# PSUM ring used by the RWKV value transposes, alongside the V projection and the side flows

A Trainium2 kernel in Tile, reviewed for correctness before it was run.

## The reference

~~~python
import math
import jax, jax.numpy as jnp
from jax import lax
import numpy as np
D_MODEL = 1024
BATCH = 1
SEQ = 512
DEPTH = 1
HEAD_DIM = 64
RWKV_HEADS = 8
ATTN_HEADS = 8
RWKV_WIDTH = RWKV_HEADS * HEAD_DIM
ATTN_WIDTH = ATTN_HEADS * HEAD_DIM
D_MIX = RWKV_WIDTH + ATTN_WIDTH
DECAY_RANK = 64
ICLR_RANK = 64
MOBA_BLOCK = 256
MOBA_TOPK = 3
Q_CHUNK = 32
RMS_EPS = 1e-6
GN_EPS = 64e-5
NEG = -1e30
N_RWKV_COLS = 3 * RWKV_WIDTH + DECAY_RANK + ICLR_RANK
N_ATTN_COLS = 3 * ATTN_WIDTH
D_IN_PROJ = N_RWKV_COLS + N_ATTN_COLS + D_MIX
RWKV_SPLITS = (RWKV_WIDTH, 2 * RWKV_WIDTH, 3 * RWKV_WIDTH, 3 * RWKV_WIDTH + DECAY_RANK)
kernel_name = "hymba_rwkv7_moba_alibi_sandwich"
def rms_norm(x, g):
    xf = x.astype(jnp.float32)
    y = xf * lax.rsqrt(jnp.mean(xf * xf, axis=-1, keepdims=True) + RMS_EPS)
    return (y * g.astype(jnp.float32)).astype(x.dtype)
def _rwkv7_step(S, inp):
    r_t, w_t, k_t, v_t, a_t, b_t = inp
    Sa = jnp.einsum('bhij,bhj->bhi', S, a_t)
    S = S * w_t[:, :, None, :] + Sa[..., None] * b_t[:, :, None, :] + v_t[..., None] * k_t[:, :, None, :]
    y = jnp.einsum('bhij,bhj->bhi', S, r_t)
    return S, y
def rwkv7_time_mix(p, mu, w0, w2, a0, a2, k_k, k_a, r_k, lnx_w, lnx_b):
    B, T, _ = p.shape
    H, N = RWKV_HEADS, HEAD_DIM
    f32 = jnp.float32
    p_prev = jnp.pad(p, ((0, 0), (1, 0), (0, 0)))[:, :T]
    p = p + (p_prev - p) * mu
    r, k, v, wd, ad = jnp.split(p, RWKV_SPLITS, axis=-1)
    w = -jax.nn.softplus(-(w0 + jnp.tanh(wd) @ w2)) - 0.5
    decay = jnp.exp(-jnp.exp(w.astype(f32)))
    a = jax.nn.sigmoid(a0 + ad @ a2)
    kk = (k * k_k).astype(f32).reshape(B, T, H, N)
    kk = kk / jnp.maximum(jnp.linalg.norm(kk, axis=-1, keepdims=True), 1e-12)
    k = k * (1 + (a - 1) * k_a)
    heads = lambda z: z.astype(f32).reshape(B, T, H, N)
    r_h, k_h, v_h, w_h, a_h = heads(r), heads(k), heads(v), heads(decay), heads(a)
    vec_a = -kk
    vec_b = kk * a_h
    tm = lambda z: jnp.moveaxis(z, 1, 0)
    S0 = jnp.zeros((B, H, N, N), f32)
    _, y = lax.scan(_rwkv7_step, S0, (tm(r_h), tm(w_h), tm(k_h), tm(v_h), tm(vec_a), tm(vec_b)))
    y = jnp.moveaxis(y, 0, 1)
    mean = jnp.mean(y, axis=-1, keepdims=True)
    var = jnp.mean(jnp.square(y - mean), axis=-1, keepdims=True)
    y = (y - mean) * lax.rsqrt(var + GN_EPS)
    y = y.reshape(B, T, H * N) * lnx_w.astype(f32) + lnx_b.astype(f32)
    bonus = jnp.sum(r_h * k_h * r_k.astype(f32), axis=-1, keepdims=True) * v_h
    y = y + bonus.reshape(B, T, H * N)
    return y.astype(p.dtype)
def moba_attention(q, k, v):
    B, T, _ = q.shape
    H, Dh, BS = ATTN_HEADS, HEAD_DIM, MOBA_BLOCK
    f32 = jnp.float32
    nb = -(-T // BS)
    tp = nb * BS
    topk = min(MOBA_TOPK, nb)
    C = Q_CHUNK
    nc = T // C
    q = q.reshape(B, T, H, Dh).transpose(0, 2, 1, 3) * (Dh ** -0.5)
    to_heads = lambda z: jnp.pad(z.reshape(B, T, H, Dh).transpose(0, 2, 1, 3),
                                 ((0, 0), (0, 0), (0, tp - T), (0, 0)))
    kp, vp = to_heads(k), to_heads(v)
    kb = kp.reshape(B, H, nb, BS, Dh)
    vb = vp.reshape(B, H, nb, BS, Dh)
    k_mean = jnp.mean(kb.astype(f32), axis=3)
    t_pos = jnp.arange(T)
    q_blk = t_pos // BS
    gate = jnp.einsum('bhtd,bhnd->bhtn', q.astype(f32), k_mean)
    past = jnp.arange(nb)[None, :] < q_blk[:, None]
    gate = jnp.where(past, gate, NEG)
    _, sel = lax.top_k(gate, topk)
    slopes = 2.0 ** (-8.0 * jnp.arange(1, H + 1, dtype=f32) / H)
    q_c = q.reshape(B, H, nc, C, Dh).transpose(2, 0, 1, 3, 4)
    sel_c = sel.reshape(B, H, nc, C, topk).transpose(2, 0, 1, 3, 4)
    b_ix = jnp.arange(B)[:, None, None, None]
    h_ix = jnp.arange(H)[None, :, None, None]
    def chunk(args):
        qc, sc, ci = args
        t = ci * C + jnp.arange(C)
        ob = (ci * C) // BS
        k_sel = kb[b_ix, h_ix, sc]
        v_sel = vb[b_ix, h_ix, sc]
        s_sel = sc[..., None] * BS + jnp.arange(BS)
        lg_sel = jnp.einsum('bhcd,bhcksd->bhcks', qc, k_sel).astype(f32)
        lg_sel = lg_sel - slopes[None, :, None, None, None] * (t[:, None, None] - s_sel).astype(f32)
        valid = jnp.arange(topk)[None, :] < (t // BS)[:, None]
        lg_sel = jnp.where(valid[:, :, None], lg_sel, NEG)
        k_own = lax.dynamic_slice_in_dim(kp, ob * BS, BS, axis=2)
        v_own = lax.dynamic_slice_in_dim(vp, ob * BS, BS, axis=2)
        s_own = ob * BS + jnp.arange(BS)
        lg_own = jnp.einsum('bhcd,bhsd->bhcs', qc, k_own).astype(f32)
        lg_own = lg_own - slopes[:, None, None] * (t[:, None] - s_own[None, :]).astype(f32)
        lg_own = jnp.where(s_own[None, :] <= t[:, None], lg_own, NEG)
        logits = jnp.concatenate([lg_sel.reshape(B, H, C, topk * BS), lg_own], axis=-1)
        prob = jax.nn.softmax(logits, axis=-1)
        p_sel = prob[..., :topk * BS].reshape(B, H, C, topk, BS).astype(vb.dtype)
        p_own = prob[..., topk * BS:].astype(vb.dtype)
        return (jnp.einsum('bhcks,bhcksd->bhcd', p_sel, v_sel)
                + jnp.einsum('bhcs,bhsd->bhcd', p_own, v_own))
    o = lax.map(chunk, (q_c, sel_c, jnp.arange(nc)))
    return o.transpose(1, 0, 3, 2, 4).reshape(B, T, H * Dh)
def setup_inputs(seed: int = 0) -> dict:
    key = jax.random.key(seed)
    ks = jax.random.split(key, 16)
    L, D = DEPTH, D_MODEL
    nrm = jax.random.normal
    return {
        "x": nrm(ks[0], (BATCH, SEQ, D), jnp.float32),
        "g_pre": 1.0 + 0.05 * nrm(ks[1], (L, D), jnp.float32),
        "w_in": nrm(ks[2], (L, D, D_IN_PROJ), jnp.float32) * D ** -0.5,
        "tshift_mu": jax.random.uniform(ks[3], (L, N_RWKV_COLS), jnp.float32),
        "w0": jax.random.uniform(ks[4], (L, RWKV_WIDTH), jnp.float32, -6.0, 1.0),
        "w2": nrm(ks[5], (L, DECAY_RANK, RWKV_WIDTH), jnp.float32) * 0.5 * DECAY_RANK ** -0.5,
        "a0": 0.1 * nrm(ks[6], (L, RWKV_WIDTH), jnp.float32),
        "a2": nrm(ks[7], (L, ICLR_RANK, RWKV_WIDTH), jnp.float32) * 0.5 * ICLR_RANK ** -0.5,
        "k_k": 0.85 + 0.05 * nrm(ks[8], (L, RWKV_WIDTH), jnp.float32),
        "k_a": 1.0 + 0.05 * nrm(ks[9], (L, RWKV_WIDTH), jnp.float32),
        "r_k": 0.1 * nrm(ks[10], (L, RWKV_HEADS, HEAD_DIM), jnp.float32),
        "lnx_w": 1.0 + 0.05 * nrm(ks[11], (L, RWKV_WIDTH), jnp.float32),
        "lnx_b": 0.02 * nrm(ks[12], (L, RWKV_WIDTH), jnp.float32),
        "w_out": nrm(ks[13], (L, D_MIX, D), jnp.float32) * D_MIX ** -0.5,
        "g_post": 1.0 + 0.05 * nrm(ks[14], (L, D), jnp.float32),
    }
def reference(x, g_pre, w_in, tshift_mu, w0, w2, a0, a2, k_k, k_a, r_k, lnx_w, lnx_b, w_out, g_post):
    for l in range(DEPTH):
        h = rms_norm(x, g_pre[l])
        proj = h @ w_in[l]
        p_rwkv = proj[..., :N_RWKV_COLS]
        p_attn = proj[..., N_RWKV_COLS:N_RWKV_COLS + N_ATTN_COLS]
        gates = proj[..., N_RWKV_COLS + N_ATTN_COLS:]
        y_r = rwkv7_time_mix(p_rwkv, tshift_mu[l], w0[l], w2[l], a0[l], a2[l],
                             k_k[l], k_a[l], r_k[l], lnx_w[l], lnx_b[l])
        q, k, v = jnp.split(p_attn, 3, axis=-1)
        y_a = moba_attention(q, k, v)
        y = jnp.concatenate([y_r, y_a], axis=-1) * jax.nn.silu(gates)
        o = y @ w_out[l]
        x = x + rms_norm(o, g_post[l])
    return x
_drawn_inputs = setup_inputs
def setup_inputs(seed=0):
    import zlib
    import numpy as np
    out = dict(_drawn_inputs(seed))
    spreads = {}
    factors = {'w2': 3.408, 'lnx_b': 4.393}
    for name, (base, spread) in spreads.items():
        noise = np.random.default_rng([zlib.crc32(name.encode()), seed]).standard_normal(out[name].shape)
        drawn = base * np.exp(spread * noise) if base else spread * noise
        out[name] = __import__('jax').numpy.asarray(drawn.astype(out[name].dtype))
    for name, factor in factors.items():
        out[name] = (out[name] * factor).astype(out[name].dtype)
    return out
~~~

## The kernel before

This version deadlocked:

~~~text
DeadlockException: Deadlock detected!
Tile UV_r_2438 (needed by I-2442, InstMemset from kernel.py::575) is waiting for a slot of tag 'UV' of pool 'big' (bufs=1); all of that tag's slots are held by UV_f_389.
Tile whi_1327 (needed by I-1329, InstActivation from kernel.py::64) is waiting for a slot of tag 'whi' (without tag= or offset=, a tile's tag is its name) of pool 'wp' (bufs=3); all of that tag's slots are held by whi_1228, whi_1271, whi_1295.
Tile ps_r_1305 (needed by I-1306, InstMatmult from kernel.py::72) is waiting for a slot of tag 'r' of pool 'pm' (bufs=1); all of that tag's slots are held by ps_r_1268.
Tile wraw_1397 (needed by I-1398, InstDMACopy from kernel.py::109) is waiting for a slot of tag 'wraw' (without tag= or offset=, a tile's tag is its name) of pool 'wp' (bufs=3); all of that tag's slots are held by wraw_1325, wraw_1349, wraw_1373.
Tile BQ_r_3255 (needed by I-3259, InstMemset from kernel.py::575) is waiting for a slot of tag 'BQ' of pool 'big' (bufs=1); all of that tag's slots are held by BQ_r_1765.
If the tiles on a line above must be live at the same time, raise bufs= for their tag or give some of them another tag.
  line 831, in kernel: with _tile.TileContext(nc) as tc:
~~~

~~~python
import math
from contextlib import ExitStack, nullcontext
import concourse.bass as bass
import concourse.tile as tile
from concourse import mybir
from concourse.masks import make_identity
from concourse._compat import with_exitstack
F32 = mybir.dt.float32
F32R = mybir.dt.float32r
I32 = mybir.dt.int32
AF = mybir.ActivationFunctionType
ALU = mybir.AluOpType
AX = mybir.AxisListType
PSUM = bass.MemoryType.PSUM
DRAM = bass.MemoryType.DRAM
T = 512
D = 1024
HD = 64
C = 64
NCH = T // C
NP = 4
NH = 8
KT = D // 128
NB = T // 128
RMS_EPS = 1e-6
GN_EPS = 64e-5
NEG = -1e30
HALF_DECAY = 0.5 * math.exp(-0.5)
MU, W0, A0, KK, KA, LNW, LNB, RK, GP = 0, 13, 17, 21, 25, 29, 33, 37, 41
NPRM = 49
T_BUFS, AT_BUFS = 7, 3
PS = {"p": 2, "s": 3, "c": 2, "r": 1}
WARM = 9
PLAN = "k1 r1 k2 r2 k3 r3 v1 v2 v3 V q0 c0 G4 G5 q1 c1 G6 G7 q2 c2 G0 G1 q3 c3 G2 G3"
MM = 232.0
@with_exitstack
def hybrid_layer(ctx, tc, x, xt, params, ranks, w_in, w_v, w_out, g_post, out):
    nc = tc.nc
    cst = ctx.enter_context(tc.tile_pool(name="cst", bufs=1))
    big = ctx.enter_context(tc.tile_pool(name="big", bufs=1))
    wp = ctx.enter_context(tc.tile_pool(name="wp", bufs=3))
    tp = ctx.enter_context(tc.tile_pool(name="tp", bufs=1))
    sm = ctx.enter_context(tc.tile_pool(name="sm", bufs=2))
    dr = ctx.enter_context(tc.tile_pool(name="dr", bufs=1, space=DRAM))
    pm = ctx.enter_context(tc.tile_pool(name="pm", bufs=2, space=PSUM))
    taken = {}
    def kept(pool, dims, dt, tag, name, bufs):
        t = pool.tile([128, *dims], dt, tag=tag, name=name, bufs=bufs)
        taken.setdefault((id(pool), tag), []).append(t.tensor.name)
        return t
    def slot(tag, *dims, dt=F32):
        return big.tile([128, *dims], dt, tag=tag, name=f"{tag}_{'r' if dt is F32R else 'f'}")
    def ring(tag, bufs, *dims, dt=F32):
        return kept(tp, dims, dt, tag, tag, bufs)
    def t2(*dims):
        return ring("t", T_BUFS, *(dims or (T,)))
    def at(*dims):
        return ring("at", AT_BUFS, *(dims or (T,)))
    def mps(tag="c"):
        return kept(pm, (512,), F32, tag, "ps_" + tag, PS[tag])
    def small(name, *shape, bufs=2):
        return sm.tile([128, *shape], F32, name=name, tag=name, bufs=bufs)
    def acp(out, in_, scale=1.0):
        nc.scalar.activation(out, in_, AF.Copy, scale=scale)
    def vcp(out, in_):
        nc.vector.tensor_copy(out, in_)
    def flat(m):
        return m.rearrange("p a b -> p (a b)")
    def mm(*args, **kw):
        return tc.keep_in_program_order(nc.tensor.matmul(*args, **kw))
    def tr(out, in_):
        return tc.keep_in_program_order(nc.tensor.transpose(out, in_, ident))
    clock, flows = [0.0], []
    def begin(gen):
        ns, wait = next(gen)
        clock[0] += ns
        flows.append([clock[0] + wait, gen])
    def side(limit):
        n = 0
        for f in list(flows):
            while n < limit and f in flows and f[0] <= clock[0]:
                try:
                    ns, wait = next(f[1])
                except StopIteration:
                    flows.remove(f)
                    break
                clock[0] += ns
                f[0] = clock[0] + wait
                n += ns > 0
    def stream(gen, limit=3):
        for ns in gen:
            clock[0] += ns
            side(limit)
    def drain(done=lambda: not flows):
        while not done():
            clock[0] = max(clock[0], min(f[0] for f in flows))
            side(1)
    def load_w(src):
        raw = wp.tile([128, 512], F32, tag="wraw", name="wraw")
        nc.sync.dma_start(raw, src)
        return raw
    xr = [slot(n, 4, T) for n in ("AR1", "BT1")]
    prm = cst.tile([128, NPRM], F32, name="prm")
    nc.sync.dma_start(prm, params)
    wr = [slot(n, 4, T) for n in ("BT0", "BQ")]
    wh, wl = ([slot(f"Am{i + j}", 4, T, dt=F32R) for j in (0, 2)] for i in range(2))
    def load_v(k):
        raw = wp.tile([128, 512], F32, tag="wraw", name="wraw")
        nc.sync.dma_start(raw.rearrange("p (i c) -> p i c", i=2),
                          w_v[:, k // 2, :, 256 * (k % 2):256 * (k % 2) + 256].rearrange("i p c -> p i c"))
        return raw
    def load_x(k):
        nc.sync.dma_start(xr[k // 4][:, k % 4, :], xt[128 * k:128 * k + 128, :])
    def load_first(j, g, c0=0, c1=512):
        for i, n in enumerate(((12, 4), (0, 8))[j]):
            nc.sync.dma_start(wr[j][:, 2 * g + i, c0:c1], w_in[n, :, 512 * g + c0:512 * g + c1])
    load_x(0)
    load_first(0, 0, 0, 128)
    load_x(1)
    load_first(0, 0, 128, 512)
    load_x(2)
    load_x(3)
    load_first(0, 1)
    for k in range(4, KT):
        load_x(k)
    for g in range(2):
        load_first(1, g)
    keep = cst.tile([128, 2 * NCH, 32], mybir.dt.bfloat16, name="keep")
    nc.vector.memset(keep, 1.0)
    nc.vector.memset(keep[:, :, 0:1], 0.0)
    ps = mps()
    for _ in range(WARM):
        mm(ps, flat(keep[:, 0:4]), flat(keep), start=True, stop=True)
    cols = cst.tile([128, 4], F32, name="cols")
    eps = cols[:, 0:1]
    for i, v in enumerate((RMS_EPS, -HALF_DECAY, 0.5, -0.5)):
        nc.vector.memset(cols[:, i:i + 1], v)
    warm = cst.tile([128, 1], F32, name="warm")
    nc.scalar.activation(warm, eps, AF.Sqrt)
    ident = cst.tile([128, 128], F32, name="ident")
    make_identity(nc, ident)
    ones = cst.tile([128, 1], F32, name="ones")
    nc.vector.memset(ones, 1.0)
    bones = t2(128)
    nc.vector.memset(bones, 0.0)
    nc.vector.memset(bones[0:64, 0:64], 1.0)
    nc.vector.memset(bones[64:128, 64:128], 1.0)
    bones_r = cst.tile([128, 128], F32R, name="bones_r")
    nc.vector.tensor_copy(bones_r, bones)
    ends = cst.tile([128, 2], F32, name="ends")
    nc.vector.tensor_copy(ends, bones[:, 0:128:64])
    mask = cst.tile([128, 2, C], mybir.dt.bfloat16, name="mask")
    nc.vector.memset(mask, 1.0)
    for g in range(2):
        for i, op in enumerate((ALU.is_gt, ALU.is_ge)):
            blk = mask[64 * g:64 * g + 64, i, :]
            nc.gpsimd.affine_select(out=blk, in_=blk, pattern=[[1, C]], compare_op=op,
                                    fill=0.0, base=0, channel_multiplier=-1)
    dist = cst.tile([128, 10, 128], mybir.dt.bfloat16, name="dist")
    alibi = cst.tile([128, NH, NB], F32, name="alibi")
    tri = cst.tile([128, 2, 128], mybir.dt.bfloat16, name="tri")
    def attn_constants():
        for b in range(NB):
            o = b * (b + 1) // 2
            nc.gpsimd.iota(dist[:, o:o + b + 1, :], pattern=[[128, b + 1], [1, 128]], base=-256,
                           channel_multiplier=0, allow_small_or_imprecise_dtypes=True)
            nc.gpsimd.affine_select(out=dist[:, o + b, :], in_=dist[:, o + b, :], pattern=[[-1, 128]],
                                    compare_op=ALU.is_ge, fill=256.0 * NEG, base=0, channel_multiplier=1)
        nc.gpsimd.iota(alibi[:, 0, :], pattern=[[128, NB]], base=-256, channel_multiplier=1,
                       allow_small_or_imprecise_dtypes=True)
        for h in range(NH - 1, -1, -1):
            nc.vector.tensor_scalar(alibi[:, h, :], alibi[:, 0, :], 2.0 ** -(h + 1), None, ALU.mult)
        nc.vector.tensor_copy(tri[:, 0, :], ident)
        nc.gpsimd.memset(tri[:, 1, :], NEG)
        nc.gpsimd.affine_select(out=tri[:, 1, :], in_=tri[:, 1, :], pattern=[[-1, 128]], compare_op=ALU.is_gt,
                                fill=0.0, base=0, channel_multiplier=1)
    attn_constants()
    def col(i):
        return prm[:, i:i + 1]
    def halves(raw, eng):
        hi = wp.tile([128, 512], F32R, tag="whi", name="whi")
        lo = wp.tile([128, 512], F32R, tag="wlo", name="wlo")
        acp(hi, raw)
        eng.tensor_sub(lo, raw, hi.bitcast(F32))
        return hi, lo
    parts, todo = {}, []
    def weights(n):
        for m in range(n, min(n + 3, len(todo))):
            if m not in parts:
                src, eng = todo[m]
                parts[m] = halves(load_v(src[1]) if isinstance(src, tuple) else load_w(src), eng)
        return parts[n]
    def product(ps, ws, g, q):
        w, h = ((ws[0], xhi), (ws[1], xhi), (ws[0], xlo))[q]
        for k in range(4):
            mm(ps, w[:, k * 128:(k + 1) * 128], h[4 * g + k], start=(g + q + k == 0), stop=(g == 1 and q == 2 and k == 3))
    xhi_t, xlo_t = slot("xhi", KT, T, dt=F32R), slot("xlo", KT, T, dt=F32R)
    xhi, xlo = [xhi_t[:, k, :] for k in range(KT)], [xlo_t[:, k, :] for k in range(KT)]
    def split_first(j, g, c0=0, c1=512):
        for i in range(2):
            m = 2 * g + i
            acp(wh[j][:, m, c0:c1], wr[j][:, m, c0:c1])
            nc.vector.tensor_sub(wl[j][:, m, c0:c1], wr[j][:, m, c0:c1], wh[j][:, m, c0:c1].bitcast(F32))
    for k in range(KT):
        xk = xr[k // 4][:, k % 4, :]
        if k == 0:
            split_first(0, 0, 0, 128)
        if k == 1:
            split_first(0, 0, 128, 512)
        if k == 4:
            split_first(0, 1)
        nc.scalar.activation(xhi[k], xk, AF.Copy, scale=col(GP + k))
        nc.vector.scalar_tensor_tensor(xlo[k], xk, col(GP + k), xhi[k].bitcast(F32), ALU.mult, ALU.subtract)
    for g in range(2):
        split_first(1, g)
    first = [mps(t) for t in "ppss"]
    def first_two(j, k0=0, k1=KT):
        for k in range(k0, k1):
            for i in range(2):
                m, cs = 2 * (k // 4) + i, slice(k % 4 * 128, k % 4 * 128 + 128)
                for n, (w, h) in enumerate(((wh[j], xhi), (wl[j], xhi), (wh[j], xlo))):
                    mm(first[2 * j + i], w[:, m, cs], h[k], start=(k == 0 and n == 0), stop=(k == KT - 1 and n == 2))
    first_two(0)
    sums = None
    for k in range(KT):
        xk = xr[k // 4][:, k % 4, :]
        sq = t2()
        if k == 0:
            nc.gpsimd.tensor_mul(sq, xk, xk)
        else:
            nc.scalar.activation(sq, xk, AF.Square)
        if k:
            nc.vector.tensor_add(sums, sums, sq)
        else:
            sums = sq
    first_two(1, 0, 2)
    omm = cst.tile([128, 13], F32, name="omm")
    nc.vector.tensor_scalar(omm, prm[:, MU:MU + 13], -1.0, 1.0, ALU.mult, ALU.add)
    hprm = cst.tile([128, 16], F32, name="hprm")
    nc.vector.tensor_scalar(hprm[:, 0:8], prm[:, W0:W0 + 8], 0.5, None, ALU.mult)
    nc.vector.tensor_scalar(hprm[:, 8:12], prm[:, KA:KA + 4], 0.5, None, ALU.mult)
    nc.vector.tensor_scalar(hprm[:, 12:16], prm[:, KA:KA + 4], -0.5, 1.0, ALU.mult, ALU.add)
    ps = mps()
    for b in range(NB):
        mm(ps[:, b:b + 1], sums[:, 128 * b:128 * b + 128], ones, start=True, stop=True)
    ss = small("ss", NB, bufs=1)
    nc.scalar.activation(ss, ps[:, 0:NB], AF.Sqrt, scale=1.0 / D, bias=eps)
    nc.vector.reciprocal(ss, ss)
    rn = t2(NB, 128)
    nc.vector.tensor_copy(rn, ss.unsqueeze(2).to_broadcast([128, NB, 128]))
    first_two(1, 2, 5)
    ps = mps()
    for b in range(NB):
        tr(ps[:, 128 * b:128 * b + 128], rn[:, b, :])
    rinv = cst.tile([128, T], F32, name="rinv")
    acp(rinv, ps)
    def shifted(ps, m):
        t, q = t2(), t2()
        nc.vector.tensor_mul(q, ps, rinv)
        acp(t, q, scale=omm[:, m:m + 1])
        nc.vector.scalar_tensor_tensor(t[:, 1:T], q[:, 0:T - 1], col(MU + m), t[:, 1:T], ALU.mult, ALU.add)
        return t
    def rsqrt(y, x):
        nc.gpsimd.tensor_tensor(y, x, cols[:, 3:4].to_broadcast(list(x.shape)), ALU.pow)
    lw = slot("V", 4, T, dt=F32R)
    la = [ring("qx", 2, T, dt=F32R) for _ in range(2)]
    def ranks_in():
        for i in range(2):
            raw = load_w(ranks[i])
            acp(lw[:, i, :], raw)
            nc.vector.tensor_sub(lw[:, 2 + i, :], raw, lw[:, i, :].bitcast(F32))
    ranks_in()
    first_two(1, 5)
    lt = shifted(first[0], 12)
    nc.scalar.activation(lt[0:64, :], lt[0:64, :], AF.Tanh)
    for i in range(2):
        src = lt[64 * i:64 * i + 64, :]
        acp(la[i][0:64, :], src)
        nc.vector.tensor_sub(la[i][64:128, :], src, la[i][0:64, :].bitcast(F32))
    dec = cst.tile([128, NCH, NP], F32, name="dec")
    bonus = [cst.tile([128, T], F32, name=f"bonus{p}") for p in range(NP)]
    AR, BT = [slot(f"AR{g}", 2, NCH, 2, C) for g in range(2)], [slot(f"BT{g}", 2, NCH, 128) for g in range(2)]
    UV = slot("UV", NCH, NH, HD)
    BKs = slot("BK", 2, NCH, 2, C)
    Am = [slot(f"Am{p}", 2, NCH, 2, C) for p in range(NP)]
    keys, bon, paired = [None] * NP, [None] * NP, [None] * NP
    v3 = lambda t: t.rearrange("p (c t) -> p c t", t=C)
    bd = dr.tile([2, NP, 2 * NCH, 32, 32], F32, name="bd")
    qd = dr.tile([2, NP, 2 * NCH, 32, 32], F32, name="qd")
    td = dr.tile([NP, 2 * NCH, 32, 32], F32, name="td")
    def rwkv_keys(p, ps):
        g, q = p // 2, p % 2
        ar = AR[g][:, q]
        k = shifted(ps, 4 + p)
        sq = t2()
        nc.scalar.activation(sq, k, AF.Square, scale=col(KK + p))
        yield 0, 0
        th = []
        for i in range(2):
            ps = mps()
            for hl in range(2):
                mm(ps, lw[:, 2 * hl + i, 128 * p:128 * p + 128], la[i], start=(hl == 0), stop=(hl == 1))
            t = at() if i else t2()
            nc.scalar.activation(t, ps, AF.Tanh, scale=0.5, bias=hprm[:, 4 * i + p:4 * i + p + 1])
            th.append(t)
        thw, tha = th
        nc.scalar.activation(thw, thw, AF.Identity, scale=-HALF_DECAY, bias=cols[:, 1:2])
        L = t2()
        nc.vector.tensor_tensor_scan(L, flat(keep), thw, 0.0, ALU.mult, ALU.add)
        L4 = L.rearrange("p (c h t) -> p c h t", h=2, t=32)
        hl = small("hl", NCH, 1)
        nc.vector.tensor_copy(hl, L4[:, :, 0, 31:32])
        nc.vector.tensor_tensor(L4[:, :, 0, :], L4[:, :, 0, :], hl.to_broadcast([128, NCH, 32]), ALU.subtract)
        dl = small("dl", NCH, 1)
        nc.vector.tensor_add(dl[:, 0:NCH - 1], L4[:, 0:NCH - 1, 1, 31:32], hl[:, 1:NCH])
        nc.scalar.activation(dec[:, 0:NCH - 1, p:p + 1], dl[:, 0:NCH - 1], AF.Exp)
        E = ring("E", 2, NCH, C + 1)
        nc.scalar.activation(E[:, :, 0:1], hl, AF.Exp, scale=-1.0)
        nc.scalar.activation(E[:, :, 1:C + 1], L.rearrange("p (c t) -> p c t", t=C), AF.Exp)
        en = at()
        nc.scalar.activation(en, L, AF.Exp, scale=-1.0)
        yield 4 * MM, 2500
        ps = mps()
        for b in range(NB):
            mm(ps[:, 2 * b:2 * b + 2], sq[:, 128 * b:128 * b + 128], ends, start=True, stop=True)
        n2 = small("n2", 2, 2 * NB)
        nc.vector.tensor_scalar(n2[:, 0, :], ps[:, 0:2 * NB], 1e-24, None, ALU.max)
        rsqrt(n2[:, 1, :], n2[:, 0, :])
        rn = t2(2 * NB, HD)
        acp(rn, n2[:, 1, :].unsqueeze(2).to_broadcast([128, 2 * NB, HD]))
        yield 900, 2500
        ps = mps()
        for b in range(NB):
            tr(ps[:, 128 * b:128 * b + 128], flat(rn[:, 2 * b:2 * b + 2, :]))
        kkn = at()
        nc.vector.scalar_tensor_tensor(kkn, k, col(KK + p), ps, ALU.mult, ALU.mult)
        BK = BKs[:, q]
        nc.vector.scalar_tensor_tensor(ar[:, :, 0, :], v3(kkn), -1.0, E[:, :, 0:C], ALU.mult, ALU.mult)
        nc.vector.tensor_mul(kkn, kkn, en)
        gk = t2()
        nc.scalar.activation(gk, tha, AF.Identity, scale=hprm[:, 8 + p:9 + p], bias=hprm[:, 12 + p:13 + p])
        nc.vector.tensor_mul(k, k, gk)
        nc.scalar.activation(tha, tha, AF.Identity, scale=0.5, bias=cols[:, 2:3])
        while p > 1 and not paired[p - 2]:
            yield 0, 300
        nc.vector.tensor_mul(BK[:, :, 0, :], v3(kkn), v3(tha))
        nc.vector.tensor_mul(BK[:, :, 1, :], v3(k), v3(en))
        keys[p] = k, E
        yield 900, 0
    def rwkv_pairs(p, ps):
        g, q = p // 2, p % 2
        r = shifted(ps, p)
        yield 0, 0
        while keys[p] is None:
            yield 0, 300
        (k, E), BK = keys[p], BKs[:, q]
        ar, bt, am = AR[g][:, q], BT[g][:, q], Am[p]
        nc.vector.tensor_mul(ar[:, :, 1, :], v3(r), E[:, :, 1:C + 1])
        yield 0, 4000
        msk = flat(mask).unsqueeze(1).to_broadcast([128, 4, 128])
        for c0 in (0, 4):
            ps = mps("r")
            for c in range(4):
                tr(ps[:, 128 * c:128 * c + 128], flat(BK[:, c0 + c]))
            acp(bt[:, c0:c0 + 4, :], ps.rearrange("p (c n) -> p c n", c=4))
            yield 900, 0
            pe = [mps("s") for _ in range(2)]
            for c in range(4):
                for e in range(2):
                    h = slice(64 * e, 64 * e + 64)
                    mm(pe[e][:, 128 * c:128 * c + 128], flat(BK[h, c0 + c]), flat(ar[h, c0 + c]), start=True, stop=True)
            for e in range(2):
                nc.vector.tensor_mul(am[:, e, c0:c0 + 4].rearrange("p c a b -> p c (a b)"),
                                     pe[e].rearrange("p (c n) -> p c n", c=4), msk)
            if c0:
                for hf in range(2):
                    d = slice(32 * hf, 32 * hf + 32)
                    nc.sync.dma_start(bd[hf, p].rearrange("n s t -> s n t"),
                                      am[d, :, :, 0, d].rearrange("s e c t -> s (e c) t"))
                paired[p] = True
            yield 1800, 1000
        nc.vector.scalar_tensor_tensor(r, r, col(RK + p), k, ALU.mult, ALU.mult)
        rk = [ring("kx", 2, T, dt=F32R) for _ in range(2)]
        acp(rk[0], r)
        nc.vector.tensor_sub(rk[1], r, rk[0].bitcast(F32))
        yield 0, 1500
        ps = mps("r")
        for i in range(2):
            mm(ps, bones_r, rk[i], start=(i == 0), stop=(i == 1))
        acp(bonus[p], ps)
        bon[p] = True
        yield 2 * MM, 0
    def rwkv_values(p, ps):
        v = shifted(ps, 8 + p)
        yield 0, 3000
        ps = mps("r")
        for b in range(NB):
            tr(ps[:, 128 * b:128 * b + 128], v[:, 128 * b:128 * b + 128])
        pv = ps.rearrange("p (b n) -> p b n", b=NB)
        for s in range(2):
            acp(UV[64:128, s:NCH:2, 2 * p:2 * p + 2, :].rearrange("p b e i -> p b (e i)"), pv[64 * s:64 * s + 64])
        while not bon[p]:
            yield 900, 300
        nc.vector.tensor_mul(bonus[p], bonus[p], v)
        yield 900, 0
    ready = {}
    def rwkv_inverse():
        bq = slot("BQ", 2, 1024)
        B, Q = (bq[:, i, :].rearrange("n (s t) -> n s t", t=32) for i in range(2))
        for p in range(NP):
            for hf in range(2):
                n = 64 * hf + 16 * p
                nc.sync.dma_start(bq[n:n + 16, 0, :], bd[hf, p].rearrange("n s t -> n (s t)"))
        yield 0, 4500
        tm = t2()
        nc.vector.tensor_copy(Q, B)
        nc.vector.memset(bq[:, 1, 0:1024:33], 1.0)
        for u in range(1, 31):
            w = 31 - u
            t = tm[:, 0:u * w].rearrange("n (s t) -> n s t", t=w)
            nc.vector.tensor_mul(t, Q[:, 0:u, u:u + 1].to_broadcast([128, u, w]),
                                 B[:, u:u + 1, u + 1:32].to_broadcast([128, u, w]))
            nc.vector.tensor_add(Q[:, 0:u, u + 1:32], Q[:, 0:u, u + 1:32], t)
            yield 0, 800
        nc.sync.dma_start(qd.rearrange("h p n s t -> (h p n) (s t)"), bq[:, 1, :])
        nc.vector.tensor_copy(B[0:64], Q[0:64].rearrange("n s t -> n t s"))
        nc.sync.dma_start(td.rearrange("p n s t -> (p n) (s t)"), bq[0:64, 0, :])
        xq = slot("BK", 2048)[0:64].rearrange("s (p e c t) -> s p e c t", p=NP, e=2, t=32)
        nc.sync.dma_start(xq[0:32].rearrange("s p e c t -> s (p e c) t"), td.rearrange("p n s t -> s (p n) t"))
        for p in range(NP):
            for hf in range(2):
                d = slice(32 * hf, 32 * hf + 32)
                nc.sync.dma_start(Am[p][d, :, :, 0, d].rearrange("s e c t -> s (e c) t"),
                                  qd[hf, p].rearrange("n s t -> s n t"))
        yield 0, 7000
        for g in range(2):
            px = mps().rearrange("s (q c t) -> s q c t", q=2, t=32)
            for q in range(2):
                for c in range(NCH):
                    for e in range(2):
                        mm(px[64 * e + 32:64 * e + 64, q, c, :], Am[2 * g + q][0:32, e, c, 0, 32:64],
                           xq[0:32, 2 * g + q, e, c, :], start=True, stop=True)
            for e in range(2):
                (acp, vcp)[e](xq[32:64, 2 * g:2 * g + 2, e], px[64 * e + 32:64 * e + 64])
        yield 2600, 500
        for g in range(2):
            px = mps().rearrange("s (q c t) -> s q c t", q=2, t=32)
            for q in range(2):
                for c in range(NCH):
                    for e in range(2):
                        mm(px[64 * e:64 * e + 32, q, c, :], xq[32:64, 2 * g + q, e, c, :],
                           Am[2 * g + q][32:64, e, c, 0, 32:64], start=True, stop=True)
            for q in range(2):
                for e in range(2):
                    (acp, vcp)[e](Am[2 * g + q][0:32, e, :, 0, 32:64], px[64 * e:64 * e + 32, q])
        ready["inverse"] = True
        yield 2600, 800
    heads = [(h, h // 2, h % 2) for h in range(NH)]
    yt = [None]
    def rwkv_chain():
        while not ready.get("inverse"):
            yield 0, 500
        yt[0] = slot("BK", NB, NH, HD)
        rows = lambda i: slice(64 * i, 64 * i + 64)
        lo, hi = rows(0), rows(1)
        def values_in(c):
            ry = mps("s").rearrange("p (h i) -> p h i", i=HD)
            for s in range(2):
                for h, p, e in heads:
                    mm(ry[rows(s), h, :], Am[p][hi, e, c, s, :], UV[hi, c, h, :], start=(h == 0), stop=False,
                       skip_group_check=True)
            return ry
        def to_state(c):
            d = mps().rearrange("p (q i) -> p q i", i=HD)[:, 0:NP]
            for h, p, e in heads:
                mm(d[rows(e), p, :], BT[p // 2][hi, p % 2, c, rows(e)], UV[hi, c, h, :], start=(p == 0), stop=False,
                   skip_group_check=True)
            return d
        ry = values_in(0)
        yield 1200, 0
        P = None
        for c in range(NCH):
            uv, last = UV[:, c], c == NCH - 1
            if c:
                for s in range(2):
                    for h, p, e in heads:
                        mm(ry[rows(s), h, :], AR[p // 2][rows(e), p % 2, c, s, :], P[rows(e), p, :], start=False,
                           stop=(s == 0 and h == NH - 1), skip_group_check=True)
            acp(uv[lo, 0:4], ry[lo, 0:4])
            vcp(uv[lo, 4:8], ry[lo, 4:8])
            yield 1200 * (c > 0), 700
            u = mps().rearrange("p (q i) -> p q i", i=HD)[:, 0:NP]
            for h, p, e in heads:
                mm(u[rows(e), p, :], Am[p][lo, e, c, 0, :], uv[lo, h, :], start=True, stop=True)
            acp(uv[lo, 0:8:2], u[lo])
            vcp(uv[lo, 1:8:2], u[hi])
            if not last:
                d = to_state(c)
            yield 600 + 600 * (not last), 600
            if not last:
                for h, p, e in heads:
                    mm(d[rows(e), p, :], BT[p // 2][lo, p % 2, c, rows(e)], uv[lo, h, :], start=False,
                       stop=(p == NP - 1), skip_group_check=True)
                Pn = ring("E", 2, NCH * (C + 1))[:, 0:NP * HD].rearrange("p (q i) -> p q i", i=HD)
                if c:
                    nc.vector.tensor_add(Pn, d, P)
                nc.vector.tensor_mul(Pn, Pn if c else d, dec[:, c, :].unsqueeze(2).to_broadcast([128, NP, HD]))
                P = Pn
            for h, p, e in heads:
                mm(ry[hi, h, :], Am[p][lo, e, c, 1, :], uv[lo, h, :], start=False, stop=(h == NH - 1),
                   skip_group_check=True)
            acp(yt[0][rows(c % 2), c // 2], ry[hi])
            if not last:
                ry = values_in(c + 1)
            yield 2400, 200
        ready["chain"] = True
        yield from rwkv_norm()
    def rwkv_norm():
        y = yt[0].rearrange("p b h i -> p (b h) i")
        s, mean = small("gn", 2, 32, bufs=1), small("mean", 32, bufs=1)
        for i in range(4):
            hs = slice(8 * i, 8 * i + 8)
            nc.vector.tensor_reduce(mean[:, hs], y[:, hs], AX.X, ALU.add)
            nc.vector.tensor_scalar(mean[:, hs], mean[:, hs], 1.0 / HD, None, ALU.mult)
            nc.vector.tensor_sub(y[:, hs], y[:, hs], mean[:, hs].unsqueeze(2).to_broadcast([128, 8, HD]))
            sq = t2(8, HD)
            nc.scalar.activation(sq, y[:, hs], AF.Square)
            nc.vector.tensor_reduce(s[:, 0, hs], sq, AX.X, ALU.add)
            nc.vector.tensor_scalar(s[:, 0, hs], s[:, 0, hs], 1.0 / HD, GN_EPS, ALU.mult, ALU.add)
            rsqrt(s[:, 1, hs], s[:, 0, hs])
            yield 0, 3000
            nc.vector.tensor_mul(y[:, hs], y[:, hs], s[:, 1, hs].unsqueeze(2).to_broadcast([128, 8, HD]))
        yield 0, 3000
        for p in range(NP):
            ps = mps("r")
            for b in range(NB):
                tr(ps[:, 128 * b:128 * b + 128], flat(yt[0][:, b, 2 * p:2 * p + 2, :]))
            yn = t2()
            nc.scalar.activation(yn, ps, AF.Identity, scale=col(LNW + p), bias=col(LNB + p))
            nc.vector.tensor_add(bonus[p], yn, bonus[p])
            yield 900, 2500
        ready["out"] = True
    V = [None]
    def attn_v(loads):
        V[0] = slot("V", NB, NH, 66)
        nc.gpsimd.memset(V[0][:, :, :, 64:65], 1.0)
        ps = [mps(t) for t in "sssr"]
        for k in range(KT):
            hi, lo = weights(loads + k)
            for j, (w, h) in enumerate(((hi, xhi), (lo, xhi), (hi, xlo))):
                for b in range(NB):
                    mm(ps[b], h[k][:, 128 * b:128 * b + 128], w, start=(k + j == 0), stop=(k == KT - 1 and j == 2))
                yield 4 * MM
        for b in range(NB):
            acp(V[0][:, b, :, 0:64], ps[b].rearrange("p (h d) -> p h d", d=HD), scale=ss[:, b:b + 1])
    qk, later = [None] * NP, {}
    def attn_q(p, ps):
        if p in (0, 3):
            u = slot("BQ", 4, T, dt=F32R)
        else:
            if p == 1:
                later["UV"] = slot("UV", 8, T, dt=F32R)
            u = later["UV"][:, 4 * p - 4:4 * p, :]
        qb, kb = [u[:, 0, :], u[:, 1, :]], [u[:, 2, :], u[:, 3, :]]
        if p % 2:
            t = slot("BT0", 4, T, dt=F32R)
            qx, kx = [t[:, 0, :], t[:, 1, :]], [t[:, 2, :], t[:, 3, :]]
        else:
            qx = [ring("qx", 2, T, dt=F32R) for _ in range(2)]
            kx = [ring("kx", 2, T, dt=F32R) for _ in range(2)]
        qk[p] = qx, kx, qb, kb
        q = t2()
        nc.vector.tensor_mul(q, ps, rinv)
        for e in range(2):
            nc.gpsimd.memset(qb[e][64:65, :].bitcast(F32), 0.0)
            nc.gpsimd.memset(kb[e][64:65, :].bitcast(F32), 1.0)
            hh, ll = slice(64 * e, 64 * e + 64), slice(64 - 64 * e, 128 - 64 * e)
            sc = 0.125 * 2.0 ** (2 * p + e + 1)
            acp(qx[e][hh, :], q[hh, :], scale=sc)
            nc.vector.scalar_tensor_tensor(qx[e][ll, :], q[hh, :], sc, qx[e][hh, :].bitcast(F32), ALU.mult, ALU.subtract)
            acp(qb[e][0:64, :], q[hh, :], scale=sc)
    def attn_k(p, ps):
        qx, kx, qb, kb = qk[p]
        k = t2()
        nc.vector.tensor_mul(k, ps, rinv)
        for e in range(2):
            hh, ll = slice(64 * e, 64 * e + 64), slice(64 - 64 * e, 128 - 64 * e)
            acp(kx[e][hh, :], k[hh, :])
            nc.vector.tensor_sub(kb[e][0:64, :], k[hh, :], kx[e][hh, :].bitcast(F32))
            acp(kx[e][ll, :], kx[e][hh, :].bitcast(F32))
        begin(attn_pair(p))
    yhi, ylo = [None] * 2, [None] * 2
    def attn_pair(p):
        qx, kx, qb, kb = qk[p]
        while not ready.get("chain"):
            yield 0, 500
        if p == 0:
            t = slot("BT1", 4, T, dt=F32R)
            yhi[1] = [t[:, i, :] for i in range(4)]
        yield 0, 2000
        m = small("mx", 2, NB)
        for e in range(2):
            for b in range(NB):
                n, ts = (b + 1) * 128, slice(128 * b, 128 * b + 128)
                ps = mps("s")
                mm(ps[:, 0:n], qx[e][:, ts], kx[e][:, 0:n], start=True, stop=False)
                mm(ps[:, 0:n], qb[e][0:65, ts], kb[e][0:65, 0:n], start=False, stop=True)
                i = b * (b + 1) // 2
                nc.vector.tensor_tensor_reduce(at()[:, 0:n], ps[:, 0:n], dist[:, i:i + b + 1, :].rearrange("p j s -> p (j s)"),
                                               -1.0, 3.0e38, ALU.add, ALU.min, m[:, e, b:b + 1])
                if b % 2:
                    yield (350, 800)[b // 2], 600
        for e in range(2):
            ps = mps("r")
            for b in range(NB):
                tr(ps[0:1, 128 * b:128 * b + 128], m[:, e, b:b + 1])
            acp(qb[e][64:65, :], ps[0:1, :])
            yield 250, 100
        yn = t2(NB, 2, HD)
        for e in range(2):
            h = 2 * p + e
            po = mps()[:, 0:NB * 66].rearrange("p (b n) -> p b n", n=66)
            PT = [None] * NB
            def times_values(j):
                for b in range(j, NB):
                    mm(po[:, b, 0:65], PT[j][:, 128 * (b - j):128 * (b - j) + 128], V[0][:, j, h, 0:65],
                       start=(j == 0 and b == 0), stop=(j == b), skip_group_check=True)
            for j in range(NB):
                n, cs = T - 128 * j, slice(128 * j, 128 * j + 128)
                ps = mps("s")
                mm(ps[:, 0:n], kx[e][:, cs], qx[e][:, 128 * j:T], start=True, stop=False)
                mm(ps[:, 0:n], kb[e][0:65, cs], qb[e][0:65, 128 * j:T], start=False, stop=False)
                mm(ps[:, 0:128], tri[:, 0, :], tri[:, 1, :], start=False, stop=True)
                PT[j] = t2()
                nc.scalar.activation(PT[j][:, 0:n], ps[:, 0:n], AF.Exp, scale=2.0 ** -(h + 1), bias=alibi[:, h, j:j + 1])
                yield 2 * MM * n / T + 80, 0
                if j:
                    times_values(j - 1)
                    yield 220 * (NB - j + 1), 0
            yield 0, 600
            times_values(NB - 1)
            rs = small("rs", NB)
            nc.vector.reciprocal(rs, po[:, :, 64])
            nc.vector.tensor_mul(yn[:, :, e, :], po[:, :, 0:64], rs.unsqueeze(2).to_broadcast([128, NB, HD]))
            yield 220, 0
        while ("G", p + 4) not in ready or (p == 0 and not ready.get("out")):
            yield 0, 500
        yield 0, 1500
        if ylo[1] is None:
            t = slot("BK", 4, T, dt=F32R)
            ylo[1] = [t[:, i, :] for i in range(4)]
        ps = mps("r")
        for b in range(NB):
            tr(ps[:, 128 * b:128 * b + 128], flat(yn[:, b]))
        gated(NP + p, ps)
        ready["attn"] = p
        yield 900, 0
    gate = [None] * 8
    def gates(i, ps):
        if i == 4:
            later["G"] = slot("yt0", 2, T)
        if i in (4, 5):
            t = later["G"][:, i - 4, :]
        else:
            n = (i - 6) % 8
            if n % 4 == 0:
                later["AR"] = slot(f"AR{n // 4}", 4, T)
            t = later["AR"][:, n % 4, :]
        gate[i] = t
        q = t2()
        nc.vector.tensor_mul(q, ps, rinv)
        nc.scalar.activation(t, q, AF.Tanh, scale=0.5)
        nc.vector.scalar_tensor_tensor(t, t, 1.0, q, ALU.add, ALU.mult)
        ready["G", i] = True
    def gated(i, src):
        y = at()
        nc.vector.scalar_tensor_tensor(y, src, 0.5, gate[i], ALU.mult, ALU.mult)
        acp(yhi[i // 4][i % 4], y)
        nc.vector.tensor_sub(ylo[i // 4][i % 4], y, yhi[i // 4][i % 4].bitcast(F32))
    who, wlo = [None] * 4, [None] * 4
    def wout(k):
        if who[k // 2] is None:
            who[k // 2] = slot(f"Am{(k // 2 + 2) % 4}", 2, 1024, dt=F32R)
            if k > 3:
                if "WL" not in later:
                    later["WL"] = slot("UV", 2, 2, 1024, dt=F32R)
                wlo[k // 2] = later["WL"][:, k // 2 - 2]
            else:
                wlo[k // 2] = slot(("BQ", "BT0")[k // 2], 2, 1024, dt=F32R)
        for n in range(2):
            cs = slice(512 * n, 512 * n + 512)
            raw = load_w(w_out[0, 128 * k:128 * k + 128, cs])
            hi, lo = who[k // 2][:, k % 2, cs], wlo[k // 2][:, k % 2, cs]
            acp(hi, raw)
            (nc.gpsimd, nc.vector)[n].tensor_sub(lo, raw, hi.bitcast(F32))
    def out_weights():
        while ready.get("attn", -1) < 2:
            yield 0, 500
        for k in range(4, 8):
            wout(k)
            yield 0, 2500
        while ready.get("attn", -1) < 3:
            yield 0, 500
        for k in range(4):
            wout(k)
            yield 0, 2500
    col0 = {"k": 512, "r": 0, "v": 1024, "q": 1664, "c": 2176, "G": 3200}
    take = {"k": lambda p, ps: begin(rwkv_keys(p, ps)), "r": lambda p, ps: begin(rwkv_pairs(p, ps)),
            "v": lambda p, ps: begin(rwkv_values(p, ps)), "q": attn_q, "c": attn_k, "G": gates}
    order = PLAN.split()
    base = []
    for name in order:
        base.append(len(todo))
        if name == "V":
            todo.extend((("V", k), nc.gpsimd) for k in range(KT))
        else:
            c0 = col0[name[0]] + 128 * int(name[1])
            todo.extend((w_in[c0 // 128, :, 512 * g:512 * g + 512], nc.gpsimd) for g in range(2))
    def projections():
        for name, n in zip(order, base):
            if name == "V":
                drain(lambda: all(paired) and all(bon))
                yield from attn_v(n)
                continue
            ps = mps("p")
            for g in range(2):
                ws = weights(n + g)
                for q in range(3):
                    product(ps, ws, g, q)
                    yield 4 * MM
            take[name[0]](int(name[1]), ps)
            if name == "r3":
                begin(rwkv_inverse())
                begin(rwkv_chain())
                begin(out_weights())
    begin(rwkv_keys(0, first[1]))
    begin(rwkv_pairs(0, first[2]))
    begin(rwkv_values(0, first[3]))
    stream(projections())
    drain(lambda: ready.get("attn", -1) == 3 and ready.get("out"))
    for ys, tag in ((yhi, "xhi"), (ylo, "xlo")):
        t = slot(tag, KT, T, dt=F32R)
        ys[0] = [t[:, i, :] for i in range(4)]
    for p in range(NP):
        gated(p, bonus[p])
    drain()
    gpb = slot("yt0", 1024)
    nc.sync.dma_start(gpb, g_post.to_broadcast([128, 1024]))
    xb = x[0].rearrange("(b p) d -> p b d", p=128)
    pieces = [(b, c) for b in range(NB) for c in ((0, 512), (512, 1024))][:-1] + [(NB - 1, (512, 768)), (NB - 1, (768, 1024))]
    acc = [None] * len(pieces)
    def half(i, g):
        b, cs = pieces[i][0], slice(*pieces[i][1])
        if g:
            acc[i] = mps("spcspcspc"[i])[:, 0:cs.stop - cs.start]
        n = 0
        for y, ws in ((yhi, who), (ylo, who), (yhi, wlo)):
            for k in range(4 * g, 4 * g + 4):
                mm(acc[i], y[g][k % 4][:, 128 * b:128 * b + 128], ws[k // 2][:, k % 2, cs], start=(g == 1 and n == 0),
                   stop=(g == 0 and n == 11))
                n += 1
    half(0, 1)
    half(1, 1)
    n = 0
    for b in range(NB):
        st = small("st", 5)
        mine = [i for i in range(len(pieces)) if pieces[i][0] == b]
        xs = [load_w(xb[:, b, 512 * n:512 * n + 512]) for n in range(2)]
        os = [at() for _ in range(2)]
        for j, i in enumerate(mine):
            if i + 2 < len(pieces):
                half(i + 2, 1)
            half(i, 0)
            cs = slice(*pieces[i][1])
            w, ps = cs.stop - cs.start, acc[i]
            sq = t2()
            nc.scalar.activation(sq[:, 0:w], ps, AF.Square, accum_out=st[:, j:j + 1])
            if j == len(mine) - 1:
                nc.vector.tensor_reduce(st[:, 3:4], st[:, 0:len(mine)], AX.X, ALU.add)
            nc.vector.tensor_mul(os[cs.start // 512][:, cs.start % 512:cs.start % 512 + w], ps, gpb[:, cs])
        nc.scalar.activation(st[:, 3:4], st[:, 3:4], AF.Sqrt, scale=1.0 / D, bias=eps)
        nc.vector.reciprocal(st[:, 3:4], st[:, 3:4])
        for i in mine:
            cs = slice(*pieces[i][1])
            n, ls = cs.start // 512, slice(cs.start % 512, cs.start % 512 + cs.stop - cs.start)
            nc.vector.scalar_tensor_tensor(os[n][:, ls], os[n][:, ls], st[:, 3:4], xs[n][:, ls], ALU.mult, ALU.add)
            nc.sync.dma_start(out[0, 128 * b:128 * b + 128, cs], os[n][:, ls])
    writer = {}
    for ins in nc.cur_bb.bb.instructions:
        for o in getattr(ins, "outs", ()):
            ap = getattr(o, "bass_ap", None)
            if ap is not None:
                writer.setdefault(ap.tensor.name, ins)
    order = {n: i for i, n in enumerate(writer)}
    for names in taken.values():
        names = sorted(names, key=order.get)
        for a, b in zip(names, names[1:]):
            tc.add_manual_dep(writer[b], writer[a].name,
                              mybir.DependencyInfo(mybir.DependencyClass.NoSync, mybir.DependencyReason.DATA),
                              reason="buffers in order")
_INS = ['x', 'xt', 'params', 'ranks', 'w_in', 'w_v', 'w_out', 'g_post']
_OUTS = [((1, 512, 1024), 'float32')]
def laid_out(x, g_pre, w_in, tshift_mu, w0, w2, a0, a2, k_k, k_a, r_k, lnx_w, lnx_b, **rest):
    import numpy as np
    vectors = [tshift_mu, w0, a0, k_k, k_a, lnx_w, lnx_b, r_k, g_pre]
    w = np.asarray(w_in)[0].reshape(KT, 128, -1, 128)
    wv = np.asarray(w_in)[0, :, 2688:3200].reshape(4, 2, 128, 2, 256)
    w2, a2 = np.asarray(w2)[0], np.asarray(a2)[0]
    return dict(rest, x=x,
                xt=np.asarray(x)[0].T,
                params=np.concatenate([np.asarray(v).reshape(-1, 128) for v in vectors]).T,
                ranks=np.stack([np.concatenate([w2, w2]), np.concatenate([a2, a2])]),
                w_in=w.transpose(2, 1, 0, 3).reshape(-1, 128, D),
                w_v=wv.transpose(3, 0, 2, 1, 4).reshape(2, 4, 128, 512))
def kernel(**inputs):
    import numpy as _np
    import concourse.bacc as _bacc
    import concourse.tile as _tile
    from concourse import mybir as _mybir
    from concourse.bass_utils import run_bass_kernel_spmd as _run
    nc = _bacc.Bacc("TRN2", target_bir_lowering=False, num_devices=1)
    inputs = laid_out(**inputs)
    arrays, args = {}, []
    for name in _INS:
        a = _np.ascontiguousarray(inputs[name])
        arrays[f"in_{name}_dram"] = a
        args.append(nc.dram_tensor(f"in_{name}_dram", a.shape, _mybir.dt.from_np(a.dtype), kind="ExternalInput").ap())
    for i, (shape, dtype) in enumerate(_OUTS):
        dt = _mybir.dt.from_np(_np.dtype(dtype))
        args.append(nc.dram_tensor(f"out_{i}_dram", shape, dt, kind="ExternalOutput").ap())
    with _tile.TileContext(nc) as tc:
        hybrid_layer(tc, *args)
    r = _run(nc, [arrays], core_ids=[0])
    got = tuple(r.results[0][f"out_{i}_dram"] for i in range(len(_OUTS)))
    return got[0]
~~~

## The change

The layer emits projections as a main stream of matmuls and interleaves RWKV and attention stages as generator flows, all in one fixed TensorE order. The V projection keeps three "s" tiles and the only "r" tile open across all eight K steps. The value transposes of `rwkv_values` therefore move from ring "r" to the two-slot ring "c", so that a value flow resumed during V does not ask for a tile that V still holds.

~~~diff
--- before.py
+++ after.py
@@ -392,9 +392,9 @@
         yield 2 * MM, 0
     def rwkv_values(p, ps):
         v = shifted(ps, 8 + p)
         yield 0, 3000
-        ps = mps("r")
+        ps = mps()
         for b in range(NB):
             tr(ps[:, 128 * b:128 * b + 128], v[:, 128 * b:128 * b + 128])
         pv = ps.rearrange("p (b n) -> p b n", b=NB)
         for s in range(2):
~~~

## The check

The check is the build for the chip, then a run in the instruction-level simulator with its race detector on. The run must end, and the outputs must be finite and agree with the reference within bounds. The ways it can end:

A. it passes
B. a data race: two accesses to the same memory (SBUF, PSUM or DRAM) that nothing orders, a PSUM bank conflict among them
C. a semaphore race: a wait that different increments can meet, or an increment or clear that is not ordered with a wait and can change what the wait sees
D. deadlock or hang: instructions wait on each other for ever, whether the build finds the cycle, the simulator stops, or the run times out
E. NaN or inf turns up in an output or on the way
F. wrong values: finite, but they differ from the reference by more than the check allows
G. a read of memory that was never written or still holds another tile's data, or an access out of bounds
H. the build refuses the kernel: no space, an operand or instruction that the hardware rules do not allow, or a check of the builder such as low-precision accumulation
I. the chip stops the program with an error

## The review, before the run

**The old deadlock.** `attn_v` allocates `ps = [mps(t) for t in "sssr"]` and evacuates only after k=7. In the report, `ps_r_1268` comes just before `whi_1271`, so it is V's tile. `ps_r_1305` is first written by a transpose, two ids after an inverse step in V's k=1. That is `rwkv_values(3)`, resumed 3000 ns after v3. `tr` and `mm` keep program order, so V's remaining matmuls sit behind a transpose that needs V's own bank.

**Does "c" cure it?** The rings take 2+3+2+1 = 8 banks, which is all of PSUM (the Trainium skill, "PSUM — Partial Sum Buffer"). In `rwkv_values` the "c" tile is filled by four transposes and read by two `acp` calls in one step. `rwkv_keys` also uses "c" within single steps. Nothing holds "c" across a yield at that time. Safe.

**Does another flow want "s" or "r" during V?**
- `drain(lambda: all(paired) and all(bon))` means every `rwkv_pairs` tile has been emitted before V.
- The chain takes "s" only after `ready["inverse"]`. Counting side calls from r3, v1 to v3 give 18 and V gives 24, so V ends at call 42.
- The inverse waits 4500 ns (five calls of 928) and runs u=1..30 at calls 5 to 34. It emits its stores at call 35 and waits 7000 ns (eight calls).
- Its first `px` matmuls come at call 43, after V's evacuation. The id gap from `wraw_1397` to `BQ_r_1765` agrees with this count. The margin is thin, but it holds.

**Big slots.**
- UV: the chain's last UV access is near call 67, and `attn_q(1)` takes UV after call 72. Safe.
- BQ: the report shows `BQ_r_1765` already placed, so the inverse's tile is released without later PE work. Safe.
- BK, BT0, BT1 and AR are taken again after the chain. Safe by the guards or by the call count.
- Ring "t": `tm`, the value tiles and the attention tiles appear to fit in seven, though this is not proved for every overlap.

**The DRAM scratch `bd` deserves the least trust.** It is written only in `rwkv_pairs`, under `if c0:`, by `nc.sync.dma_start(bd[hf, p]...)`, just before `paired[p] = True`. It is read at the top of `rwkv_inverse`, before that generator's first yield, for all four p.

`begin` executes `next(gen)` at once. At r3, `take["r"]` calls `begin(rwkv_pairs(3, ps))`, which runs only `shifted` and stops at `yield 0, 0`. The same iteration then runs `begin(rwkv_inverse())`. No `side()` call lies between them.

So all eight loads of `bd` are emitted while `paired[3]` is still None. The writes of `bd[0, 3]` and `bd[1, 3]` come at least 4000 ns of emission clock later. The 4500 ns after the loads is only emission pacing and orders nothing. The drain before V is too late, and the inverse has no `all(paired)` guard.

Dependencies follow the order of the code, so this pair becomes write-after-read: the store waits for the load. There is no race and no cycle. The load simply fetches scratch that was never written.

It fills partitions 48–63 and 112–127 of `bq[:, 0]`. `tensor_copy(Q, B)` and the products carry it on. `qd` takes it to `Am[3]`, and the chain carries it into heads 6 and 7. `w_out` then mixes it into every output column. Never-written memory is NaN here, so the fault should show at the load, at the first vector read, or later as NaN. The earlier build stopped in scheduling, so no run had exposed this.

**Other checks.**
- The UV layout from the "c" tile matches the old one; shape and dtype are unchanged.
- `bonus[p]` is multiplied only after `bon[p]`. Safe.
- The numerics of the high/low splits are untouched.

Chances: A 6%, B 2%, C 1%, D 12%, E 31%, F 5%, G 41%, H 1%, I 1%.

Forecast: G.

## The result

The version produced NaN or inf.

~~~text
NonfiniteError: bd_395 has 16384 nan elements, 100%
~~~

## The repair

A later version passed the same check. Against the failing version:

~~~diff
--- before.py
+++ after.py
@@ -405,6 +405,8 @@
         yield 900, 0
     ready = {}
     def rwkv_inverse():
+        while not all(paired):
+            yield 0, 300
         bq = slot("BQ", 2, 1024)
         B, Q = (bq[:, i, :].rearrange("n (s t) -> n s t", t=32) for i in range(2))
         for p in range(NP):
@@ -464,39 +466,38 @@
         rows = lambda i: slice(64 * i, 64 * i + 64)
         lo, hi = rows(0), rows(1)
         def values_in(c):
-            ry = mps("s").rearrange("p (h i) -> p h i", i=HD)
-            for s in range(2):
+            ry = [mps("ss"[e] if c % 2 == 0 else "sr"[e])[:, 0:NP * HD].rearrange("p (q i) -> p q i", i=HD) for e in range(2)]
+            for s in (1, 0):
                 for h, p, e in heads:
-                    mm(ry[rows(s), h, :], Am[p][hi, e, c, s, :], UV[hi, c, h, :], start=(h == 0), stop=False,
+                    mm(ry[e][rows(s), p, :], Am[p][hi, e, c, s, :], UV[hi, c, h, :], start=(p == 0), stop=False,
                        skip_group_check=True)
             return ry
-        def to_state(c):
-            d = mps().rearrange("p (q i) -> p q i", i=HD)[:, 0:NP]
-            for h, p, e in heads:
-                mm(d[rows(e), p, :], BT[p // 2][hi, p % 2, c, rows(e)], UV[hi, c, h, :], start=(p == 0), stop=False,
-                   skip_group_check=True)
-            return d
         ry = values_in(0)
         yield 1200, 0
         P = None
         for c in range(NCH):
             uv, last = UV[:, c], c == NCH - 1
             if c:
-                for s in range(2):
+                for s in (1, 0):
                     for h, p, e in heads:
-                        mm(ry[rows(s), h, :], AR[p // 2][rows(e), p % 2, c, s, :], P[rows(e), p, :], start=False,
-                           stop=(s == 0 and h == NH - 1), skip_group_check=True)
-            acp(uv[lo, 0:4], ry[lo, 0:4])
-            vcp(uv[lo, 4:8], ry[lo, 4:8])
-            yield 1200 * (c > 0), 700
-            u = mps().rearrange("p (q i) -> p q i", i=HD)[:, 0:NP]
+                        mm(ry[e][rows(s), p, :], AR[p // 2][rows(e), p % 2, c, s, :], P[rows(e), p, :], start=False,
+                           stop=(s == 0 and p == NP - 1), skip_group_check=True)
+            acp(uv[lo, 0:8:2], ry[0][lo])
+            vcp(uv[lo, 1:8:2], ry[1][lo])
+            if not last:
+                d = mps()[:, 0:NP * HD].rearrange("p (q i) -> p q i", i=HD)
+                for h, p, e in heads:
+                    mm(d[rows(e), p, :], BT[p // 2][hi, p % 2, c, rows(e)], UV[hi, c, h, :], start=(p == 0), stop=False,
+                       skip_group_check=True)
+            yield 1200 * (c > 0) + 600, 400
+            u = mps()[:, 0:NP * HD].rearrange("p (q i) -> p q i", i=HD)
             for h, p, e in heads:
                 mm(u[rows(e), p, :], Am[p][lo, e, c, 0, :], uv[lo, h, :], start=True, stop=True)
             acp(uv[lo, 0:8:2], u[lo])
             vcp(uv[lo, 1:8:2], u[hi])
             if not last:
-                d = to_state(c)
-            yield 600 + 600 * (not last), 600
+                rn = values_in(c + 1)
+            yield 600 + 1200 * (not last), 100
             if not last:
                 for h, p, e in heads:
                     mm(d[rows(e), p, :], BT[p // 2][lo, p % 2, c, rows(e)], uv[lo, h, :], start=False,
@@ -507,12 +508,12 @@
                 nc.vector.tensor_mul(Pn, Pn if c else d, dec[:, c, :].unsqueeze(2).to_broadcast([128, NP, HD]))
                 P = Pn
             for h, p, e in heads:
-                mm(ry[hi, h, :], Am[p][lo, e, c, 1, :], uv[lo, h, :], start=False, stop=(h == NH - 1),
+                mm(ry[e][hi, p, :], Am[p][lo, e, c, 1, :], uv[lo, h, :], start=False, stop=(p == NP - 1),
                    skip_group_check=True)
-            acp(yt[0][rows(c % 2), c // 2], ry[hi])
-            if not last:
-                ry = values_in(c + 1)
-            yield 2400, 200
+            for e in range(2):
+                acp(yt[0][rows(c % 2), c // 2, e:8:2], ry[e][hi])
+            ry = None if last else rn
+            yield 1200, 700
         ready["chain"] = True
         yield from rwkv_norm()
     def rwkv_norm():
~~~

## Which parts matter

Each of these was run through the same check:

- only the part of the repair at lines 408 to 408 (from `bq = slot("BQ", 2, 1024)`) of the failing version: failed with a data race ("PsumBankConflict: PSUM bank conflict (core 0): PE WRITE(ps_c_1728) and the earlier PE WRITE(ps_c_1728) both use PSUM bank 1, partitions 0-31, and nothing orders them: the earlier instruction is PE instruction #801 and engine PE is only synchronized with PE instructions through #794. PSUM collision: two Tensor Engine matmuls from different row tiles (stationary operands at SBUF partitions 64 and 0, tiling mode 64x64) write the same PSUM bank quadrant (partitions 0-63 and 0-63) without ordering. The PE array runs different row tiles of one tiling mode conc")
- only the part of the repair at lines 485 to 492 (from `for s in range(2):`) of the failing version: was refused by the build ("IndexError: slice (Some(0), Some(64), None) for dimension 0 is out of range [0, 8] for [8, 64] /   line 744, in hybrid_layer: stream(projections()) /   line 93, in stream: side(limit)")
- only the part of the repair at lines 510 to 515 (from `mm(ry[hi, h, :], Am[p][lo, e, c, 1, :], uv[lo, h, :], start=False, sto`) of the failing version: was refused by the build ("IndexError: too many indices for AP: access pattern is 2-dimensional, but 3 were indexed /   line 739, in hybrid_layer: stream(projections()) /   line 93, in stream: side(limit)")
- the repair without its part at lines 408 to 408 (from `bq = slot("BQ", 2, 1024)`) of the failing version: produced NaN or inf, as before
- the repair without its part at lines 467 to 478 (from `ry = mps("s").rearrange("p (h i) -> p h i", i=HD)`) of the failing version: was refused by the build ("IndexError: slice (Some(0), Some(64), None) for dimension 0 is out of range [0, 8] for [8, 64] /   line 746, in hybrid_layer: stream(projections()) /   line 93, in stream: side(limit)")

## Why

The fault is an order of emission. `rwkv_inverse` loads the DRAM scratch before its first yield: `nc.sync.dma_start(bq[n:n + 16, 0, :], bd[hf, p]...)`, for every `p` and both `hf`. The only stores to `bd` are in `rwkv_pairs`, under `if c0:`, just before `paired[p] = True`.

`begin` runs `ns, wait = next(gen)` at once, so a flow's first segment is emitted at the call. When r3 is taken, `begin(rwkv_pairs(3, ps))` emits only `shifted` and stops at `yield 0, 0`. The same trip of `projections` then calls `begin(rwkv_inverse())`, with no `side()` between, so all eight loads are emitted there.

The stores for `p` = 3 need at least five more resumptions of `rwkv_pairs(3)`. These end at `yield 0, 4000`, the c0 = 0 transposes, the c0 = 0 scores, the c0 = 4 transposes, and the c0 = 4 scores with the stores. The `yield 0, 4500` comes after the loads and only paces later emission. `drain(lambda: all(paired) and all(bon))` is reached only at V.

The message fits. `bd` has 2·4·16·32·32 = 131072 elements, and one `bd[hf, p]` has 16·32·32 = 16384. "16384 nan elements, 100%" fits one such block, none of it written. The blocks of `p` = 3 are certainly unwritten at their loads. The message does not say which block it met, and whether `p` = 2 was stored in time is not counted out here.

The edited line is not the cause. It moves the value transposes off "r", and this version got past the build's deadlock into a run. The loads stood the same way in the deadlocked version.

The part at line 408 removes the NaN:

`while not all(paired):`
`    yield 0, 300`

It puts the loads after every store in code order, so the dependency tracking makes each load wait for its data. That is a cure, not a silenced check. Without it, the rest of the repair "produced NaN or inf, as before". With it alone, the NaN is gone and the run stops at a PSUM bank conflict.

That conflict is a second, separate fault. Among the "c" tiles, only `d` is written by stationary operands at partitions 64 and 0: `to_state` uses `BT...[hi, ...]` and the later accumulation uses `BT...[lo, ...]`. The lo matmuls wait for `uv[lo]`, copied from `u`. The `u` matmuls were emitted before `to_state`, so that wait does not cover `to_state`.

The repair emits the hi matmuls before `u`, so the wait on `u`'s copies covers them. It also splits `ry` by `e`. In the old code the `AR[p // 2][rows(e), ...]` matmuls alternate row tiles in one `ry` bank. That this also conflicts was not run on its own.

The chain edits (lines 467–478, 485–492, 498–499, 510–515) have nothing to do with the NaN. Those that index the new `ry` list depend on each other, and each incomplete selection of the chain edits that was run was refused by the build. Which of them are needed is therefore not settled singly; only the whole repair is shown to pass.

## On a chip

By the code, yes: the load would fetch whatever the scratch held, and that would pass through `bq`, `qd` and `Am[3]` into heads 6 and 7 and then through `w_out` into every output column, with nothing in the program to notice it. No chip run is shown.

## The review in hindsight

The review named the cause exactly: "So all eight loads of `bd` are emitted while `paired[3]` is still None." It then forecast G at 41% against E at 31%, and the result was E.

The step that went wrong is the choice after its own sentence: "Never-written memory is NaN here, so the fault should show at the load, at the first vector read, or later as NaN." With never-written DRAM held as NaN, the NaN is met here at the load itself, so that sentence argues for E. G would need the simulator to refuse the read. `bd`, `qd` and `td` are three separately named tiles of `dr`, each made once, so no earlier tile's bytes lie under `bd`. What remains is a read of NaN-filled memory.

It gave B 2% and did not examine the row tiles of the chain. The second fault, shown by the run with line 408 alone, could be read there. `to_state` writes `d[rows(e), p, :]` from partitions 64–127, and the later loop writes the same places from partitions 0–63, with only `u`'s copies to wait on. That did not decide this result, but a repair limited to the guard would have failed.

## What to carry to other kernels

When flows are Python generators and the starter advances each one at once, as `begin` does here, the first segment is emitted when the flow is begun. Check that every load of a DRAM scratch comes after its stores in emission order, and guard it by a flag set after the stores; a pacing delay behind the load does not order it. When a change clears a deadlock, read the later stages as new code, since the deadlocked version was not run: here an unwritten scratch and a PSUM conflict both lay behind it. For matmuls from different row tiles of one tiling mode into one bank and quadrant, find the wait or explicit drain that covers the earlier one; the Trainium skill's page "PSUM — Partial Sum Buffer" leaves that ordering to software.
